# A change to a kernel

A Trainium2 kernel in Tile. Each change is traced through the code before it is run; then its result is given, and at the end why.

## The inputs

From the reference program:

~~~python
D_MODEL = 2048
BATCH = 1
SEQ = 256
DEPTH = 1
MEM_LEN = 256
EPS = 1e-6
POOL_WINDOWS = (2, 4, 8, 16)
POOL_GROUP_DIM = D_MODEL // 8
POOL_DIM = POOL_GROUP_DIM * len(POOL_WINDOWS)
HGRN_DK = 128
HGRN_DV = 128
HGRN_HEADS = D_MODEL // 256
HGRN_DIM = HGRN_HEADS * HGRN_DK
MIX_DIM = POOL_DIM + HGRN_DIM
IN_DIM = POOL_DIM + 4 * HGRN_DIM
CHUNK = 64
XATTN_HEADS = 4
XATTN_HEAD_DIM = D_MODEL // XATTN_HEADS
N_GROUPS = 4
EXPERTS_PER_GROUP = 4
N_EXPERTS = N_GROUPS * EXPERTS_PER_GROUP
TOP_K_INNER = 2
D_EXPERT = D_MODEL // 4
kernel_name = "hybrid_pool_hgrn2_memxattn_hmoe"
_drawn_inputs = setup_inputs
def setup_inputs(seed: int = 0) -> dict:
    key = jax.random.key(seed)
    ks = jax.random.split(key, 24)
    f32 = jnp.float32
    def nrm(k, shape, scale):
        return jax.random.normal(k, shape, f32) * scale
    def gain(k, shape):
        return 1.0 + 0.02 * jax.random.normal(k, shape, f32)
    return {
        "x": nrm(ks[0], (BATCH, SEQ, D_MODEL), 1.0),
        "mem": nrm(ks[1], (BATCH, MEM_LEN, D_MODEL), 1.0),
        "norm_mix": gain(ks[2], (DEPTH, D_MODEL)),
        "w_in": nrm(ks[3], (DEPTH, D_MODEL, IN_DIM), D_MODEL ** -0.5),
        "pool_w": nrm(ks[4], (DEPTH, len(POOL_WINDOWS), POOL_GROUP_DIM, POOL_GROUP_DIM), POOL_GROUP_DIM ** -0.5),
        "pool_scale": gain(ks[5], (DEPTH, POOL_DIM)),
        "hgrn_lb_logits": nrm(ks[6], (DEPTH + 1, HGRN_DIM), 0.5),
        "hgrn_norm": gain(ks[7], (DEPTH, HGRN_DV)),
        "w_out": nrm(ks[8], (DEPTH, MIX_DIM, D_MODEL), MIX_DIM ** -0.5),
        "norm_xattn": gain(ks[9], (DEPTH, D_MODEL)),
        "norm_mem": gain(ks[10], (DEPTH, D_MODEL)),
        "xattn_wq": nrm(ks[11], (DEPTH, D_MODEL, D_MODEL), D_MODEL ** -0.5),
        "xattn_wk": nrm(ks[12], (DEPTH, D_MODEL, D_MODEL), D_MODEL ** -0.5),
        "xattn_wv": nrm(ks[13], (DEPTH, D_MODEL, D_MODEL), D_MODEL ** -0.5),
        "xattn_wo": nrm(ks[14], (DEPTH, D_MODEL, D_MODEL), D_MODEL ** -0.5),
        "norm_ffn": gain(ks[15], (DEPTH, D_MODEL)),
        "router_group": nrm(ks[16], (DEPTH, D_MODEL, N_GROUPS), D_MODEL ** -0.5),
        "router_expert": nrm(ks[17], (DEPTH, D_MODEL, N_EXPERTS), D_MODEL ** -0.5),
        "w_gate": nrm(ks[18], (DEPTH, N_EXPERTS, D_MODEL, D_EXPERT), D_MODEL ** -0.5),
        "w_up": nrm(ks[19], (DEPTH, N_EXPERTS, D_MODEL, D_EXPERT), D_MODEL ** -0.5),
        "w_down": nrm(ks[20], (DEPTH, N_EXPERTS, D_EXPERT, D_MODEL), D_EXPERT ** -0.5),
        "norm_final": gain(ks[21], (D_MODEL,)),
    }
def setup_inputs(seed=0):
    import zlib
    import numpy as np
    out = dict(_drawn_inputs(seed))
    spreads = {}
    factors = {'norm_mix': 2.831,
     'pool_scale': 3.425,
     'hgrn_norm': 3.231,
     'norm_xattn': 4.833,
     'norm_mem': 8.0,
     'norm_ffn': 3.733,
     'norm_final': 2.759}
    for name, (base, spread) in spreads.items():
        noise = np.random.default_rng([zlib.crc32(name.encode()), seed]).standard_normal(out[name].shape)
        drawn = base * np.exp(spread * noise) if base else spread * noise
        out[name] = __import__('jax').numpy.asarray(drawn.astype(out[name].dtype))
    for name, factor in factors.items():
        out[name] = (out[name] * factor).astype(out[name].dtype)
    return out
~~~

## The kernel

This version passes the check below. Parts that the changes do not touch are left out, as marked.

~~~python
import math
from contextlib import ExitStack
import concourse.bass as bass
import concourse.tile as tile
from concourse import mybir
from concourse._compat import with_exitstack
F32 = mybir.dt.float32
F32R = mybir.dt.float32r
I32 = mybir.dt.int32
I8 = mybir.dt.int8
AF = mybir.ActivationFunctionType
OP = mybir.AluOpType
AX = mybir.AxisListType
PSUM = bass.MemoryType.PSUM
D, T, KT, HEADS, DF, NE = 2048, 256, 16, 8, 512, 16
EPS = 1e-6
WINDOWS = (2, 4, 8, 16)
LEVELS = (2, 4, 8, 16, 32, 64, 128)
CAP = 64
WARM = 6
R1, R1B, R2, RAW = 5, 1, 2, 6
SLOTS = R1 + R1B + 1 + R2 + 1
TWO63 = float(2.0 ** 63)
TINY = float(2.0 ** -60)
LAST = (slice(0, 256), slice(256, 384), slice(384, 512))
C_ID, C_ONES, C_IOTA, C_TRI, C_LOW, C_SEL, C_LEV = 0, 128, 256, 320, 448, 464, 484
C_END = C_LEV + 64 * len(LEVELS)
V_MIX, V_XA, V_MEM, V_FFN, V_FIN, V_PS, V_LB0, V_LB1, V_HN, V_END = 0, 16, 32, 48, 64, 80, 88, 96, 104, 105
@with_exitstack
def tile_layer(ctx, tc, a, out, dbg=None):
    nc = tc.nc
    V, S, G, PE, SY = nc.vector, nc.scalar, nc.gpsimd, nc.tensor, nc.sync
    mm = PE.matmul
    def f(ap):
        return ap.bitcast(F32)
    consts = ctx.enter_context(tc.tile_pool(name="consts", bufs=1))
    stat = ctx.enter_context(tc.tile_pool(name="stat", bufs=1))
    raw = ctx.enter_context(tc.tile_pool(name="raw", bufs=4))
    raws = [0]
    dense = ctx.enter_context(ExitStack())
    wp = dense.enter_context(tc.tile_pool(name="wp", bufs=3))
    act2 = dense.enter_context(tc.tile_pool(name="act2", bufs=8))
    dst = dense.enter_context(tc.tile_pool(name="dst", bufs=1))
    half1 = dense.enter_context(ExitStack())
    act1 = half1.enter_context(tc.tile_pool(name="act1", bufs=8))
    attv = dense.enter_context(ExitStack())
    kvv = attv.enter_context(tc.tile_pool(name="kvv", bufs=4))
    wx = attv.enter_context(tc.tile_pool(name="wx", bufs=2))
    kvk = attv.enter_context(tc.tile_pool(name="kvk", bufs=4))
    actB = attv.enter_context(tc.tile_pool(name="actB", bufs=KT))
    pmm = dense.enter_context(tc.tile_pool(name="pmm", bufs=4, space=PSUM))
    psm = dense.enter_context(tc.tile_pool(name="psm", bufs=4, space=PSUM))
    ctx.enter_context(tc.manual_schedule(engines={mybir.EngineType.SP, mybir.EngineType.PE}))
    now, due = [0], []
    def at(d, fn):
        due.append((now[0] + d, len(due), fn))
    def step():
        now[0] += 1
        while True:
            ready = sorted((x for x in due if x[0] <= now[0]), key=lambda x: x[:2])
            if not ready:
                return
            i = due.index(ready[0])
            due[i] = (math.inf,) + due[i][1:]
            ready[0][2]()
    def flush():
        while any(x[0] < math.inf for x in due):
            step()
    pieces, state = [], {"dma": 0, "split": 0}
    rawt, hil = {}, {}
    def add_pieces(ap, order=None):
        i = len(pieces)
        for n in order or range(ap.shape[0]):
            pieces.append(ap[n])
        return i
    def raw_tile():
        n = raws[0] % RAW
        raws[0] += 1
        if n < 4:
            return raw.tile([128, 1024], F32, name="raw")
        return raw.tile([128, 1024], F32, name="rx", bufs=2)
    def load_raw(ap):
        t = raw_tile()
        SY.dma_start(t, ap)
        return t
    def load(n):
        while state["dma"] <= min(n, len(pieces) - 1):
            i = state["dma"]
            rawt[i] = load_raw(pieces[i])
            state["dma"] += 1
    def split_ap(pool, src):
        hi = pool.tile([128, 1024], F32R, name="wh")
        lo = pool.tile([128, 1024], F32R, name="wl")
        S.activation(hi, src, AF.Copy)
        state["ins"] = V.tensor_tensor(lo, src, f(hi), op=OP.subtract).ins
        return hi, lo
    AHEAD = 2
    def weights(i):
        while state["split"] <= min(i + AHEAD, len(pieces) - 1):
            s = state["split"]
            load(s + RAW - 2)
            hil[s] = split_ap(wp, rawt.pop(s))
            state["split"] += 1
        return hil.pop(i)
    def act_tile(pool):
        return pool.tile([128, 2, T], F32R, name="act")
    def actA(kt):
        return act1 if kt < 8 else act2
    def act_scaled(dst, src, col):
        S.activation(dst[:, 0], src, AF.Copy, scale=col)
        V.scalar_tensor_tensor(dst[:, 1], src, col, f(dst[:, 0]), op0=OP.mult, op1=OP.subtract)
    def act_plain(dst, src):
        S.activation(dst[:, 0], src, AF.Copy)
        V.tensor_tensor(dst[:, 1], src, f(dst[:, 0]), op=OP.subtract)
    def mm_tile(w=512):
        return pmm.tile([128, 512], F32, name="mm")[:, :w]
    def sm_tile(w=T):
        return psm.tile([128, 512], F32, name="sm")[:, :w]
    def half_t(ps, i, xs, h, first, last):
        step()
        hi, lo = weights(i)
        for k in range(8):
            sl = slice(128 * k, 128 * k + 128)
            x = xs[8 * h + k]
            mm(ps, hi[:, sl], x.rearrange("p a t -> p (a t)"), start=first and k == 0, stop=False)
        for k in range(8):
            mm(ps[:, :T], lo[:, 128 * k:128 * k + 128], xs[8 * h + k][:, 0], start=False, stop=last and k == 7)
    def joined(dst, ps):
        V.tensor_reduce(dst, ps.rearrange("p (a t) -> p t a", a=2), AX.X, OP.add)
    def proj_t(i0, xs):
        ps = mm_tile()
        for h in range(2):
            half_t(ps, i0 + h, xs, h, h == 0, h == 1)
        return ps
    def proj_n(i0, xs):
        ps = [mm_tile() for _ in range(2)]
# ... lines 137 to 149 left out
    def inv_rms(dst, ps, n):
        S.activation(dst, ps, AF.Ln, bias=eps, scale=1.0 / n)
        S.activation(dst, dst, AF.Exp, scale=-0.5)
    def rms_bcast(dst, sq):
        ps = sm_tile()
        mm(ps, ones, sq, start=True, stop=True)
        inv_rms(dst, ps, D)
    def rms_cols(dst, *sqs):
        ps = sm_tile(2)
        for t in range(2):
            for i, sq in enumerate(sqs):
                mm(ps[:, t:t + 1], sq[:, 128 * t:128 * t + 128], ones[:, :1], start=i == 0,
                   stop=i == len(sqs) - 1)
        inv_rms(dst, ps, D)
    def add_sq(sq, src, kt):
        t = sq if kt == 0 else dst.tile([128, T], F32, name="sqt", bufs=2)
        G.tensor_tensor(t, src, src, op=OP.mult)
        if kt:
            G.tensor_tensor(sq, sq, t, op=OP.add)
    def out_order(n_first):
        o = [(j, 1) for j in range(n_first)] + [(j, 0) for j in range(n_first)]
        return o + [(j, h) for j in range(n_first, KT) for h in (0, 1)]
# ... lines 172 to 181 left out
    vec = consts.tile([128, V_END], F32, name="vec")
# ... lines 183 to 185 left out
    tok = firsts.enter_context(tc.tile_pool(name="tok", bufs=4))
    zero = firsts.enter_context(tc.tile_pool(name="zero", bufs=1)).tile([128, T], F32, name="zero")
    G.memset(zero, 0.0)
    idle = sm_tile()
    for i in range(WARM):
        mm(idle, zero[:, :128], zero, start=True, stop=True)
    def load_tokens(ap):
        t = tok.tile([128, 1024], F32, name="tok")
        SY.dma_start(t, ap)
        return t
    load(0)
    mt = [load_tokens(a["memT"][0])]
    mt.append(load_tokens(a["memT"][1]))
    load(1)
    mt += [load_tokens(a["memT"][c]) for c in (2, 3)]
    load(3)
    lbv = consts.tile([128, 16], F32, name="lbv")
    SY.dma_start(lbv, a["vec"][:, V_LB0:V_LB0 + 16])
    cst = consts.tile([128, C_TRI], F32, name="cst")
    SY.dma_start(cst, a["cst"][:, :C_TRI])
    ident, ones = cst[:, C_ID:C_ID + 128], cst[:, C_ONES:C_ONES + 128]
    iota = cst[:, C_IOTA:C_IOTA + 64]
    eps = consts.tile([128, 1], F32, name="eps")
    V.memset(eps, EPS)
    def normed(pool, load_c, gain, sq):
        xs, held = [], {}
        def src(kt):
            c, k = divmod(kt, 4)
            if k == 0 and c not in held:
                held[c] = load_c(c)
            return held[c][:, 256 * k:256 * k + 256]
        def job(kt):
            x = act_tile(pool(kt))
            act_scaled(x, src(kt), vec[:, gain + kt:gain + kt + 1])
            xs.append(x)
        return (xs, [lambda kt=kt: job(kt) for kt in range(KT)],
                [lambda kt=kt: add_sq(sq, src(kt), kt) for kt in range(KT)])
    def stats(name):
        return (dst.tile([128, T], F32, name=name + "b"), dst.tile([128, 2], F32, name=name + "c"))
    sqm = dst.tile([128, T], F32, name="sqx")
    rmb, rmc = stats("rm")
    m1, jobs, squares = normed(lambda kt: actB, lambda c: mt[c], V_MEM, sqm)
    hil[0] = [wp.tile([128, 1024], F32R, name=n) for n in ("wh", "wl")]
    S.activation(hil[0][0], rawt[0], AF.Copy)
    for j in jobs[:8]:
        j()
    V.tensor_tensor(hil[0][1], rawt.pop(0), f(hil[0][0]), op=OP.subtract)
    state["split"] = 1
    head = [mm_tile() for _ in range(2)]
    half_t(head[0], i_k, m1, 0, True, False)
    for j in jobs[8:]:
        j()
    half_t(head[1], i_k + 1, m1, 0, True, False)
    mark = stat.tile([128, 1], F32, name="mark")
    first = f(hil[3][1])[:, :1]
    late = G.tensor_tensor(mark, first, first, op=OP.mult)
    def behind(j):
        with tc.issue_after(late.ins):
            j()
    for kt, j in enumerate(squares):
        at(2 + kt // 2, lambda j=j: behind(j))
    at(18, lambda: (rms_bcast(rmb, sqm), rms_cols(rmc, sqm)))
    half_t(head[0], i_k + 2, m1, 1, False, True)
    half_t(head[1], i_k + 3, m1, 1, False, True)
    sqx = dst.tile([128, T], F32, name="sqx")
    r1b = dst.tile([128, T], F32, name="r1b")
    h1, xt = [], {}
    def square(kt):
        c, k = divmod(kt, 4)
        if k == 0:
            xt[c] = load_tokens(a["xP"][c])
        add_sq(sqx, xt[c][:, 256 * k:256 * k + 256], kt)
    def normal(kt):
        c, k = divmod(kt, 4)
        x = act_tile(actA(kt))
        n = dst.tile([128, T], F32, name="sqt", bufs=2)
        V.scalar_tensor_tensor(n, xt[c][:, 256 * k:256 * k + 256], vec[:, V_MIX + kt:V_MIX + kt + 1], r1b,
                               op0=OP.mult, op1=OP.mult)
        S.activation(x[:, 0], n, AF.Copy)
        V.tensor_tensor(x[:, 1], n, f(x[:, 0]), op=OP.subtract)
        h1.append(x)
    for kt in range(KT):
        at(14 + kt, lambda kt=kt: square(kt))
    at(33, lambda: rms_bcast(r1b, sqx))
    kts = [None] * 4
    for j in range(KT):
        if j % 4 == 0:
            kts[j // 4] = kvk.tile([128, 1024], F32, name="kk")
        ps = head[j] if j < 2 else proj_t(i_k + 2 * j, m1)
# ... lines 275 to 279 left out
    for b in range(4):
        v = kvv.tile([128, 1024], F32, name="vv")
        ps = proj_n(i_vv + 8 * b, m1)
        for t in range(2):
            S.activation(v[:, 512 * t:512 * t + 512], ps[t], AF.Copy, scale=rmc[:, t:t + 1])
        vts.append(v)
    firsts.close()
    lbt = consts.tile([128, 5, 8], F32, name="lbt")
# ... lines 288 to 302 left out
    hv = mixers.enter_context(tc.tile_pool(name="hv", bufs=1, side="right"))
    v_nat = hv.tile([128, 2, 1024], F32, name="v_nat")
    hg = mixers.enter_context(tc.tile_pool(name="hg", bufs=1))
    lev = hg.tile([128, len(LEVELS) * 64], I8, name="lev")
    lev_raw = raw_tile()[:, :len(LEVELS) * 64]
    SY.dma_start(lev_raw, a["cst"][:, C_LEV:])
    V.tensor_copy(lev, lev_raw)
    for b in range(2):
        ps = proj_n(i_v + 8 * b, h1)
        for t in range(2):
            S.activation(v_nat[:, t, 512 * b:512 * b + 512], ps[t], AF.Copy)
    def sigmoid(dst, src):
        S.activation(dst, src, AF.Exp, scale=-1.0)
        V.tensor_scalar(dst, dst, TWO63, 1.0, op0=OP.min, op1=OP.add)
        S.activation(dst, dst, AF.Ln)
        S.activation(dst, dst, AF.Exp, scale=-1.0)
    def one(name, bufs):
        return hg.tile([128, T], F32, name=name, bufs=bufs)
    def hgrn_head(h):
        base = i_h + 6 * h
        kq = hg.tile([128, 2, T], F32, name="kq", bufs=2)
        ps = proj_t(base, h1)
# ... lines 325 to 332 left out
        for t in range(2):
            ts = slice(128 * t, 128 * t + 128)
            V.tensor_tensor_scan(ca[:, ts], ones, sg[:, ts], 0.0, OP.mult, OP.add)
        ps = proj_t(base + 2, h1)
        x = one("pre", 3)
# ... lines 338 to 343 left out
        ps = proj_t(base + 4, h1)
# ... lines 345 to 347 left out
        sigmoid(sg, x)
        V.scalar_tensor_tensor(gate, sg, vec[:, V_HN:V_HN + 1], x, op0=OP.mult, op1=OP.mult)
    def hgrn_mix(h, kq, ca, gate):
        sc = hg.tile([128, 3, 128], F32, name="sc", bufs=2)
        diag = sc[:, 0:3:2]
        def two(ap):
            return ap.rearrange("p (t n) -> p t n", t=2)
        def self_score():
            ps = sm_tile()
            for t in range(2):
                ts = slice(128 * t, 128 * t + 128)
                mm(ps[:, ts], kq[:, 0, ts], kq[:, 1, ts], start=True, stop=True)
            V.tensor_tensor(diag, two(ps), ident[:, None, :].to_broadcast([128, 2, 128]), op=OP.mult)
        xls = {}
        def scaled(li):
            e, xl = one("e", 4), one("xl", 6)
            xls[li] = xl
            if li == len(LEVELS):
                V.tensor_tensor(e[:, :128], ca[:, 127:128].to_broadcast([128, 128]), ca[:, :128], op=OP.subtract)
                S.activation(e[:, :128], e[:, :128], AF.Exp)
# ... lines 368 to 371 left out
            B = LEVELS[li]
            nb, hb = T // B, B // 2
            av, ev, xv = (t.rearrange("p (n b) -> p n b", b=B) for t in (ca, e, xl))
            V.tensor_tensor(ev, av, av[:, :, hb - 1:hb].to_broadcast([128, nb, B]), op=OP.subtract)
            S.activation(ev[:, :, :hb], ev[:, :, :hb], AF.Exp, scale=-1.0)
            S.activation(ev[:, :, hb:], ev[:, :, hb:], AF.Exp)
            for s in range(2):
# ... lines 379 to 381 left out
        def late(ap, B):
            if len(ap.shape) == 3:
                return ap.rearrange("p t (n b) -> p t n b", b=B)[:, :, :, B // 2:]
            return ap.rearrange("p (n b) -> p n b", b=B)[:, :, B // 2:]
        def score4(li):
            four = sm_tile(512)
            pss = [(i, four[:, 128 * (i - li):128 * (i - li) + 128]) for i in range(li, li + 4)]
            for i, ps in pss:
                xl = xls.pop(i)
                if i == len(LEVELS):
                    mm(ps, xl[:, :128], xl[:, 128:], start=True, stop=True)
                    continue
                B = LEVELS[i]
                for t in range(2):
                    ts = slice(128 * t, 128 * t + 128)
                    mm(ps[:, 64 * t:64 * t + 64].rearrange("p (n b) -> p n b", b=B // 2), xl[:, ts], late(xl[:, ts], B),
                       start=True, stop=True)
            for i, ps in pss:
                if i == len(LEVELS):
                    S.activation(sc[:, 1], ps, AF.Copy)
                    continue
                h2 = LEVELS[i] // 2
# ... lines 404 to 407 left out
        def value():
            vs = slice(128 * h, 128 * h + 128)
            po = sm_tile()
            mm(po, v_nat[:, 0, vs], sc[:, 0:2].rearrange("p a b -> p (a b)"), start=True, stop=False)
            mm(po[:, 128:], v_nat[:, 1, vs], sc[:, 2], start=False, stop=True)
            sq = one("post", 3)
            S.activation(sq, po, AF.Square)
            hold.update(po=po, sq=sq)
        def norm():
            pr = sm_tile()
            mm(pr, ones, hold["sq"], start=True, stop=True)
            r = one("post", 3)
            inv_rms(r, pr, 128)
            G.tensor_tensor(r, r, gate, op=OP.mult)
            o = one("post", 3)
            V.tensor_tensor(o, hold["po"], r, op=OP.mult)
            m = act_tile(actB)
            act_plain(m, o)
            mix[8 + h] = m
        at(5, self_score)
        for li in range(len(LEVELS) + 1):
            at(1 + li // 2, lambda li=li: scaled(li))
            if li % 4 == 0:
# ... lines 431 to 436 left out
    def pool_load(b):
        bands[b] = split_ap(wx, load_raw(a["pool"][2 * b]))[0].rearrange("p (w t n) -> p w t n", w=2, t=2)
    def pool_load2(b):
        pws[b] = split_ap(wx, load_raw(a["pool"][2 * b + 1]))
    pls = {}
    def pool_mean(g):
# ... lines 443 to 446 left out
        for c in range(2):
# ... lines 448 to 454 left out
            ph = hg.tile([128, T], F32R, name="xl", bufs=6)
            pw = hg.tile([128, T], F32R, name="e", bufs=4)
            S.activation(ph, pf, AF.Copy)
            V.tensor_tensor(pw, pf, f(ph), op=OP.subtract)
            pls[g].append((ph, pw))
    def pool_map(g):
        b, w = divmod(g, 2)
        hi, lo = pws[b]
        for d in range(2):
# ... lines 464 to 472 left out
            j = 2 * g + d
            act_scaled(m, ps, vec[:, V_PS + j:V_PS + j + 1])
            mix[j] = m
    def means(b):
        pool_mean(2 * b)
        pool_mean(2 * b + 1)
    def maps(b):
        pool_map(2 * b)
        pool_map(2 * b + 1)
# ... lines 482 to 484 left out
        ps = proj_n(i_u + 8 * b, h1)
# ... lines 486 to 498 left out
    def added(j, ps):
        for o in (0, T):
            V.tensor_tensor(xT[:, j], xT[:, j], ps[:, o:o + T], op=OP.add)
    sq2 = dst.tile([128, T], F32, name="sqx")
    h2 = []
    op, finish = {}, []
    for n, (j, h) in enumerate(o_order):
# ... lines 506 to 509 left out
        if n == 4:
            assert not any(x[0] < math.inf for x in due)
            mixers.close()
            keep = ctx.enter_context(tc.tile_pool(name="keep", bufs=1, side="right"))
            xT = keep.tile([128, KT, T], F32, name="xT")
            for c in range(4):
                SY.dma_start(xT[:, 4 * c:4 * c + 4].rearrange("p k t -> p (k t)"), a["xP"][c])
        if not first:
            finish.append(j)
        while xT is not None and finish:
            jj = finish.pop(0)
            ps = op[jj]
            added(jj, ps)
            x = act_tile(actA(jj))
            act_scaled(x, xT[:, jj], vec[:, V_XA + jj:V_XA + jj + 1])
            h2.append(x)
            add_sq(sq2, xT[:, jj], jj)
    atts = attv.enter_context(ExitStack())
    att = atts.enter_context(tc.tile_pool(name="attn", bufs=1))
    r2c = dst.tile([128, 2], F32, name="r2c")
    def q_scale():
        rms_cols(r2c, sq2)
        V.tensor_scalar(r2c, r2c, 512.0 ** -0.5, None, op0=OP.mult)
    at(4, q_scale)
    sm = [att.tile([128, 4, T], F32, name=f"sm{t}") for t in range(2)]
    red = att.tile([128, 2, 4, 4], F32, name="red")
    ksp, vsp, pTs, qts = {}, {}, {}, {}
    def k_split(h):
        ksp[h] = split_ap(wx, kts[h])
    def v_split(h):
        vsp[h] = split_ap(wx, vts[h])
    def scores(h):
        hi, lo = ksp[h]
        for t in range(2):
# ... lines 544 to 555 left out
            V.tensor_scalar(c[0], c[0], r2c[:, t:t + 1], -1.0, op0=OP.mult, op1=OP.mult)
            S.activation(s, s, AF.Exp, bias=c[0], scale=r2c[:, t:t + 1], accum_out=c[1])
            V.reciprocal(c[2], c[1])
            V.tensor_scalar(s, s, c[2], None, op0=OP.mult)
    def turn(h):
        pT = psm.tile([128, 2, T], F32, name="sm")
        for t in range(2):
            for m in range(2):
                PE.transpose(pT[:, m, 128 * t:128 * t + 128], sm[t][:, h, 128 * m:128 * m + 128], ident)
        p = att.tile([128, 2, 2, T], F32R, name="pT", bufs=2)
        S.activation(p[:, 0], pT, AF.Copy)
        V.tensor_tensor(p[:, 1], pT, f(p[:, 0]), op=OP.subtract)
        pTs[h] = p
    o2 = []
    def values(h):
        p = pTs[h]
        hi, lo = vsp[h]
        for j in range(4):
# ... lines 574 to 580 left out
            act_plain(x, ps)
            o2.append(x)
    k_split(0)
    for h in range(4):
        qts[h] = []
        for j in range(4):
            ps = proj_t(i_q + 2 * (4 * h + j), h2)
            q = act_tile(actB)
            qf = dst.tile([128, T], F32, name="sqt", bufs=2)
            joined(qf, ps)
            act_plain(q, qf)
            qts[h].append(q)
        if h < 3:
            at(2, lambda h=h: scores(h))
# ... lines 595 to 599 left out
    values(0)
    v_split(1)
    scores(3)
    v_split(2)
    values(1)
    at(1, lambda: v_split(3))
    at(2, lambda: turn(2))
    at(3, lambda: (values(2), turn(3)))
    at(4, lambda: values(3))
    order = []
    for g in range(NE // 4):
        for q in range(4):
            order += [a[n][p, q] for p in (2 * g, 2 * g + 1) for n in ("w_gate", "w_up")]
        order += [a["w_down"][p, c] for p in (2 * g, 2 * g + 1) for c in range(4)]
    rings, parts, units, taken = {}, [0], [], [0]
    slots = [0]
    def slot():
        n = slots[0] % SLOTS
        slots[0] += 1
        if n == R1 + R1B:
            return [raw.tile([128, 1024], F32, name="raw") for _ in range(4)], None
        if n == SLOTS - 1:
            t = keep.tile([128, KT, T], F32, name="xT").rearrange("p k t -> p (k t)")
        else:
            r = "ring1" if n < R1 else "ring1b" if n < R1 + R1B else "ring2"
            t = rings[r].tile([128, 4096], F32, name="wpiece")
        return [t[:, 1024 * i:1024 * i + 1024] for i in range(4)], t
    def fetch(n, halves=False):
        while parts[0] < min(n, 2 * len(order)):
            i, h = divmod(parts[0], 2)
            parts[0] += 1
            if h == 0:
                units.append(slot())
            quarters, whole = units[i]
            if i == len(order) - 1:
                if h == 1:
                    for c in LAST:
                        SY.dma_start(whole[:, 8 * c.start:8 * c.stop], a["w_last"][:, 8 * c.start:8 * c.stop])
            elif whole is None:
                for j in (2 * h, 2 * h + 1):
                    SY.dma_start(quarters[j].rearrange("p (k n) -> p k n", n=512),
                                 order[i][:, h, 2 * (j % 2):2 * (j % 2) + 2])
            elif halves:
                SY.dma_start(whole[:, 2048 * h:2048 * h + 2048].rearrange("p (k n) -> p k n", n=512), order[i][:, h])
            elif h == 0:
                SY.dma_start(whole.rearrange("p (s k n) -> p s k n", s=2, n=512), order[i])
    def unit():
        i = taken[0]
        taken[0] += 1
        fetch(2 * i + 2)
        quarters = units[i][0]
        if i == len(order) - 1:
            whole = units[i][1]
            return lambda s, k, c: whole[:, 8 * c.start:8 * c.stop].rearrange("p (i n) -> p i n", i=8)[:, 4 * s + k]
        return lambda s, k: quarters[2 * s + k // 2][:, 512 * (k % 2):512 * (k % 2) + 512]
    sq3 = dst.tile([128, T], F32, name="sqx")
    def group_logits(g):
        for c in range(4):
            mm(pl4[32 * c:32 * c + 32], rtg[:, 4 * g + c], xT[:, 4 * g + c], start=g == 0, stop=g == 2)
    def fold_logits():
        S.activation(l4, pl4, AF.Copy)
        for t in range(2):
            mm(pl[:, t], l4[:, 128 * t:128 * t + 128], sel, start=t == 0, stop=False, skip_group_check=True)
    def logits(j):
        for t in range(2):
            mm(pl[:, t], xT[:, j, 128 * t:128 * t + 128], rtg[:, j, :20], start=False, stop=j == KT - 1,
               skip_group_check=True)
    def to_rows(j, pt=None):
        pt = sm_tile() if pt is None else pt
        for t in range(2):
            ts = slice(128 * t, 128 * t + 128)
            PE.transpose(pt[:, ts], xT[:, j, ts], ident)
        S.activation(hn[:, :, 128 * j:128 * j + 128], pt.rearrange("p (t n) -> p t n", t=2), AF.Copy)
    opened = None
    for n, (j, h) in enumerate(wo_order):
        ps = mm_tile()
        half_t(ps, i_wo + n, o2, h, True, True)
        added(j, ps)
        if opened is None and len(o2) == KT:
            attv.close()
            hnp = ctx.enter_context(tc.tile_pool(name="hnp", bufs=1, side="right"))
            hn = hnp.tile([128, 2, D], F32, name="hn")
            rt = ctx.enter_context(tc.tile_pool(name="route", bufs=1, side="right"))
            rings["ring1"] = ctx.enter_context(tc.tile_pool(name="ring1", bufs=R1, side="right", reuse_waits="tile"))
            dr = ctx.enter_context(tc.tile_pool(name="dr", bufs=1, space=bass.MemoryType.DRAM))
            xs = dr.tile([128, KT, T], F32, name="xs")
            opened = n
        if n == KT - 1:
            half1.close()
            rings["ring1b"] = ctx.enter_context(tc.tile_pool(name="ring1b", bufs=R1B, side="right", reuse_waits="tile"))
        if n == KT + 1:
            rtd = dense.enter_context(tc.tile_pool(name="rtd", bufs=1))
            rtr = rtd.tile([128, KT, 20], F32, name="rtr")
            SY.dma_start(rtr.rearrange("p k n -> p (k n)"), a["rt"])
            rtg = rtd.tile([128, KT, 32], F32, name="rtg")
            G.memset(rtg, 0.0)
            V.tensor_tensor(rtg[:, :, :20], rtr, vec[:, V_FFN:V_FFN + KT, None].to_broadcast([128, KT, 20]),
                            op=OP.mult)
            trior = dst.tile([128, 256], F32R, name="rmb")
            cst2 = rtd.tile([128, C_LEV - C_TRI], F32, name="cst2")
            SY.dma_start(cst2, a["cst"][:, C_TRI:C_LEV])
            low, sel = cst2[:, 128:144], cst2[:, 144:164]
            S.activation(trior[:, :128], ones, AF.Copy)
            S.activation(trior[:, 128:], cst2[:, :128], AF.Copy)
            l4 = dst.tile([128, T], F32, name="r1b")
            pl4 = sm_tile()
            pl = sm_tile(40).rearrange("p (t n) -> p t n", t=2)
        if h == 1:
            if j % 2 and j < KT - 1:
                at(2, lambda j=j: SY.dma_start(xs[:, j - 1:j + 1], xT[:, j - 1:j + 1]))
            if j < KT - 1:
# ... lines 711 to 718 left out
            else:
                sql = dst.tile([128, T], F32, name="sqt", bufs=2)
                S.activation(sql, xT[:, j], AF.Square)
        if opened is not None:
            early = min(1 + 3 * (n - opened + 1) // 7, 2 * R1 if n <= KT else 2 * (R1 + R1B))
            fetch(early if n < 2 * KT - 3 else 2 * (R1 + R1B) + 2, halves=True)
    flush()
    logits(KT - 1)
    r3c = stat.tile([128, 2], F32, name="r3c")
# ... lines 728 to 732 left out
    sets = rt.tile([128, 10, 4], F32, name="sets")
    V.tensor_copy(sets, pl.rearrange("p t (s e) -> p (t s) e", e=4))
    gt, eq = (rtd.tile([128, 10, 4, 4], F32, name=n) for n in ("gt", "eq"))
# ... lines 736 to 740 left out
    place = rt.tile([128, 2, 5, 4], F32, name="place")
    V.tensor_reduce(place.rearrange("p t s e -> p (t s) e"), gt, AX.X, OP.add)
    ohg = rt.tile([128, 2, 4], F32, name="ohg")
    V.tensor_scalar(ohg, place[:, :, 0], 0.0, None, op0=OP.is_equal)
    pe = place[:, :, 1:5]
    def each(ap):
        return ap[:, :, :, None].to_broadcast([128, 2, 4, 4])
    mask = rtd.tile([128, 2, 4, 4], F32R, name="mask")
# ... lines 749 to 751 left out
    pk = sm_tile(32)
    mm(pk, tri_r, masks, start=True, stop=False, skip_group_check=True)
    mm(pk[:, 16:], ones_r, masks[:, :16], start=False, stop=True, skip_group_check=True)
    pos = rt.tile([128, 2, NE], F32, name="pos")
    placed = V.scalar_tensor_tensor(pos.rearrange("p t e -> p (t e)"), pk, 1.0, f(masks), op0=OP.add, op1=OP.mult)
    pn = sm_tile(16)
    mm(pn, ones_r, masks[:, :16], start=True, stop=False)
    mm(pn, ones_r, masks[:, 16:], start=False, stop=True)
    for j in range(8, KT):
        to_rows(j)
    most, mosti = rt.tile([128, 1], F32, name="most"), rt.tile([128, 1], I32, name="mosti")
# ... lines 763 to 766 left out
    def rows_split(q, i):
        t = raw.tile([128, 2, 2, 256], F32R, name="rx", bufs=2)
        o = 512 * q + 256 * i
        src = hn[:, :, o:o + 256]
        S.activation(t[:, 0], src, AF.Copy)
        V.tensor_tensor(t[:, 1], src, f(t[:, 0]), op=OP.subtract)
        return t
    with tc.high_priority(), tc.issue_after(masked.ins):
        firsts2 = [rows_split(0, i) for i in range(2)]
    def weights_of():
        scratch, used = ew.tile([128, 512], F32, name="yl"), [0]
        def small(n):
            used[0] += n
            return scratch[:, used[0] - n:used[0]]
# ... lines 781 to 790 left out
        for t in range(2):
            r = r3c[:, t:t + 1]
            S.activation(eg[:, t], val[:, 5 * t], AF.Exp, scale=r, accum_out=pg[:, t:t + 1])
            S.activation(c2[:, t], two[:, t, 1:], AF.Exp, scale=r)
        V.tensor_scalar(c1, c2, 1.0, None, op0=OP.add)
        V.tensor_tensor(c1, c1, pg[:, :, None].to_broadcast([128, 2, 4]), op=OP.mult)
# ... lines 797 to 799 left out
        comb, more = rt.tile([128, 2, NE], F32, name="comb"), small(32).rearrange("p (t g e) -> p t g e", t=2, g=4)
# ... lines 801 to 803 left out
        V.tensor_tensor(c4, c4, more, op=OP.add)
        return comb
    rings["ring2"] = ctx.enter_context(tc.tile_pool(name="ring2", bufs=R2, reuse_waits="tile"))
    ew = ctx.enter_context(tc.tile_pool(name="ew", bufs=1, reuse_waits="tile"))
    pgu = ctx.enter_context(tc.tile_pool(name="pgu", bufs=4, space=PSUM, reuse_waits="tile"))
    pdn = ctx.enter_context(tc.tile_pool(name="pdn", bufs=2, space=PSUM, reuse_waits="tile"))
    pms = ctx.enter_context(tc.tile_pool(name="pms", bufs=2, space=PSUM, reuse_waits="tile"))
    fetch(2 * (SLOTS - 1))
    SY.dma_start(xs[:, KT - 2:], xT[:, KT - 2:])
    fetch(2 * SLOTS)
    HS = (slice(0, 64), slice(64, 128))
    ssq = rt.tile([128, 2, 6], F32, name="ssq")
    def square_sum(t, i, c):
        junk = ew.tile([128, DF], F32, name="sg", bufs=2)[:, :c.stop - c.start]
        S.activation(junk, hn[:, t, c], AF.Square, accum_out=ssq[:, t, i:i + 1])
    def gain_rows(quarters):
        for c in range(4):
            d = quarters[2 + c % 2][:, :512].rearrange("p (k n) -> p k n", n=128)
            for k in range(4):
                S.activation(d[:, k], ident, AF.Copy, scale=vec[:, V_FIN + 4 * c + k:V_FIN + 4 * c + k + 1])
            ps = pgu.tile([128, 512], F32, name="gu")
            mm(ps, ones, d.rearrange("p k n -> p (k n)"), start=True, stop=True)
            S.activation(quarters[c // 2][:, 512 * (c % 2):512 * (c % 2) + 512], ps, AF.Copy)
        return [quarters[c // 2][:, 512 * (c % 2):512 * (c % 2) + 512] for c in range(4)]
    def gains(c):
        for t in range(2):
            G.tensor_tensor(fo[:, t, 512 * c:512 * c + 512], hn[:, t, 512 * c:512 * c + 512], gain[c], op=OP.mult)
    def final_norm(fo, gain, n, gained):
        tot, r = (rt.tile([128, 2], F32, name=x, bufs=2) for x in ("tot", "fin"))
        V.tensor_reduce(tot, ssq[:, :, :n], AX.X, OP.add)
        inv_rms(r, tot, D)
        for t, c, e in ((0, 0, S), (1, 2, V), (0, 1, S), (0, 2, V), (0, 3, V), (1, 0, S), (1, 3, V), (1, 1, V)):
            o, x, rc = fo[:, t, 512 * c:512 * c + 512], hn[:, t, 512 * c:512 * c + 512], r[:, t:t + 1]
            if c not in gained:
                V.scalar_tensor_tensor(o, x, rc, gain[c], op0=OP.mult, op1=OP.mult)
            elif e is S:
                S.activation(o, o, AF.Copy, scale=rc)
            else:
                V.tensor_scalar(o, o, rc, None, op0=OP.mult)
            SY.dma_start(out[:, t, 512 * c:512 * c + 512], o)
    def onehot(g):
        oh = ew.tile([128, 2, 256], F32R, name="oh")
        for t in range(2):
            V.tensor_tensor(oh[:, t].rearrange("p (s n) -> p s n", s=4),
                            iota[:, None, :].to_broadcast([128, 4, 64]),
                            pos[:, t, 4 * g:4 * g + 4, None].to_broadcast([128, 4, 64]), op=OP.is_equal)
        return oh
    def gather(h, q, i, oh, hl=None):
        hl = hl or rows_split(q, i)
        ps = pms.tile([128, 2, 256], F32, name="ms")
        for j in range(2):
            sl = slice(128 * j, 128 * j + 128)
            for n in range(4):
                t, part = divmod(n, 2)
                mm(ps[:, j], hl[:, part, t, sl], oh[:, t], start=n == 0, stop=n == 3)
        k = V_FFN + 4 * q + 2 * i
        V.tensor_tensor(h[:, 2 * i:2 * i + 2], ps, vec[:, k:k + 2, None].to_broadcast([128, 2, 256]), op=OP.mult)
    def slots_of(g, b, oh):
        cw = pms.tile([128, 512], F32, name="ms")
# ... lines 863 to 866 left out
        cwt = rt.tile([128, 3], F32, name="cwt", bufs=4)
        V.tensor_copy(cwt[:, 0:2], cw[:, 0:2])
        V.tensor_scalar(cwt[:, 2:3], cw[:, 1:2], -1.0, None, op0=OP.mult)
        pt = pms.tile([128, 4, 128], F32, name="ms")
        for t in range(2):
            PE.transpose(pt[:, t], f(oh[:, t, 128 * b:128 * b + 128]), ident)
        ocT = ew.tile([128, T], F32R, name="ocT", bufs=2)
        V.tensor_copy(ocT, pt[:, 0:2].rearrange("p a b -> p (a b)"))
        return cwt, ocT
    def hidden(pg, pu, cwt):
        sg = ew.tile([128, DF], F32, name="sg", bufs=2)
        S.activation(sg, pg, AF.Exp, scale=cwt[:, 2:3])
        V.tensor_scalar(sg, sg, TWO63, 1.0, op0=OP.min, op1=OP.add)
        S.activation(sg, sg, AF.Ln)
        S.activation(sg, sg, AF.Exp, scale=-1.0)
        V.scalar_tensor_tensor(sg, pg, cwt[:, 1:2], sg, op0=OP.mult, op1=OP.mult)
        V.scalar_tensor_tensor(sg, pu, cwt[:, 1:2], sg, op0=OP.mult, op1=OP.mult)
        return sg
    def new_h():
        return ew.tile([128, 4, 256], F32, name="hgT", bufs=2)
    def scatter(ocT, last, c, cols, yh, yl):
        w = cols.stop - cols.start
        n = 1 if w == 512 else 2
        o = 512 * c + cols.start
        for t0 in range(0, 2, n):
            ps = pms.tile([128, 512], F32, name="ms")[:, :n * w].rearrange("p (t n) -> p t n", t=n)
            for i in range(n):
                to = ocT[:, 128 * (t0 + i):128 * (t0 + i) + 128]
                mm(ps[:, i], to, yh, start=True, stop=False)
                mm(ps[:, i], to, yl, start=False, stop=True)
            x = hn[:, t0:t0 + n, o:o + w]
            V.tensor_tensor(x, x, ps, op=OP.add)
            if last:
                for t in range(t0, t0 + n):
                    square_sum(t, sums[c, cols.start], slice(o, o + w))
    sums = {k: i for i, k in enumerate([(0, 0), (1, 0), (2, 0)] + [(3, c.start) for c in LAST])}
    with tc.issue_after(placed.ins):
        oh = onehot(0)
    hs = {0: new_h()}
    for i in range(2):
        gather(hs[0], 0, i, oh, firsts2[i])
    comb = weights_of()
    cr = rt.tile([128, 2, NE, 2], F32, name="cr")
    V.tensor_copy(cr[:, :, :, 0], comb)
    V.tensor_copy(cr[:, :, :, 1], r3c[:, :, None].to_broadcast([128, 2, NE]))
    before = []
    for g in range(NE // 4):
        acc = [[pgu.tile([128, 512], F32, name="gu") for _ in range(2)] for _ in range(2)]
        sgs = [None, None]
        for q in range(4):
            h = hs.pop(q)
            more = [] if q == 3 or q + 1 in hs else [0, 1]
            if more:
                hs[q + 1] = new_h()
            for b in range(2):
                for ps in acc[b]:
                    w = unit()
                    for k in range(4):
                        kt = 4 * q + k
                        for s in range(2):
                            o = 128 * b + 64 * s
                            mm(ps[HS[s]], h[:, k, o:o + 64], w(s, k), start=kt == 0, stop=kt == KT - 1)
                    if before:
                        scatter(*before.pop())
                    if more:
                        gather(hs[q + 1], q + 1, more.pop(0), oh)
                if q == 3:
                    sgs[b] = hidden(*acc[b], places[b][0])
            if q == 2:
                places = [slots_of(g, b, oh) for b in range(2)]
        more = []
        if g < NE // 4 - 1:
            oh = onehot(g + 1)
            more = [(q, i) for q in range(2) for i in range(2)]
        def gather_next():
            if more:
                q, i = more.pop(0)
                if i == 0:
                    hs[q] = new_h()
                gather(hs[q], q, i, oh)
        def turned(b, pool, name):
            pt = pms.tile([128, 4, 128], F32, name="ms")
            for k in range(4):
                PE.transpose(pt[:, k], sgs[b][:, 128 * k:128 * k + 128], ident)
            hT = pool.tile([128, 1024] if name == "hgT" else [128, 512], F32, name=name, bufs=2)
            hT = hT[:, :512].rearrange("p (a b) -> p a b", a=4)
            S.activation(hT, pt, AF.Copy)
            return hT
        end = g == NE // 4 - 1
        hT = turned(0, ew, "sg")
        for b in range(2):
            last = end and b == 1
            cwt, ocT = places[b]
            gather_next()
            if end and b == 0:
                fetch(2 * len(order))
                gain = gain_rows(slot()[0])
                fo = slot()[1].rearrange("p (t n) -> p t n", t=2)
            for c in range(4):
                w = unit()
                for cols in LAST if last and c == 3 else (slice(0, 512),):
                    ps = pdn.tile([128, 512], F32, name="dn")[:, cols]
                    for k in range(4):
                        for s in range(2):
                            mm(ps[HS[s]], hT[:, k, HS[s]], w(s, k, cols) if last and c == 3 else w(s, k),
                               start=k == 0, stop=k == 3)
                    if before:
                        scatter(*before.pop())
                    if last and 0 < c < 3:
                        gains(c - 1)
                    if last and c == 3 and cols.start == 0:
                        gains(2)
                    if cols.start == 256:
                        yh, yl = (ew.tile([128, 1024], F32R, name="hgT", bufs=2)[:, cols] for _ in range(2))
                    else:
                        yh, yl = (ew.tile([128, 512], F32R, name=n)[:, cols] for n in ("yh", "yl"))
                    S.activation(yh, ps, AF.Copy, scale=cwt[:, 0:1])
                    V.scalar_tensor_tensor(yl, ps, cwt[:, 0:1], f(yh), op0=OP.mult, op1=OP.subtract)
                    before.append((ocT, last, c, cols, yh, yl))
                    if c == 1 and not last:
                        gather_next()
                if b == 0 and c == (2 if end else 3):
                    hT1 = turned(1, ew, "hgT" if end else "sg")
            hT = hT1
    scatter(*before.pop())
    final_norm(fo, gain, 6, (0, 1, 2))
    def overflow():
        co = rt.tile([128, 2, NE], F32, name="ohr")
        V.tensor_scalar(co, pos, float(CAP) + 0.5, None, op0=OP.is_gt)
        V.tensor_tensor(co, co, comb, op=OP.mult)
        cd = dr.tile([NE // 2, 2, T], F32, name="cd")
        cT = ew.tile([16, T], F32, name="yh")
        for t in range(2):
            ps = pms.tile([128, 512], F32, name="ms")
            PE.transpose(ps[:16, :128], co[:, t], ident)
            V.tensor_copy(cT[:, 128 * t:128 * t + 128], ps[:16, :128])
        SY.dma_start(cd.rearrange("a b t -> (a b) t"), cT)
        h8 = rings["ring1"].tile([128, 4096], F32, name="wpiece").rearrange("p (k t) -> p k t", t=T)
        SY.dma_start(h8, xs)
        ps = pgu.tile([128, 512], F32, name="gu")[:, :T]
        for kt in range(KT):
            sq = ew.tile([128, T], F32, name="sg", bufs=2)
            S.activation(sq, h8[:, kt], AF.Square)
            mm(ps, ones, sq, start=kt == 0, stop=kt == KT - 1)
        r3b = ew.tile([128, T], F32, name="yl")
        inv_rms(r3b, ps, D)
        hT = [h8[:, kt] for kt in range(KT)]
        for kt, h in enumerate(hT):
            V.scalar_tensor_tensor(h, h, vec[:, V_FFN + kt:V_FFN + kt + 1], r3b, op0=OP.mult, op1=OP.mult)
        with tc.For_i(0, NE // 2, 1) as e:
            def w8(name, q, s):
                t = rings["ring1"].tile([128, 4096], F32, name="wpiece").rearrange("p (q k n) -> p q k n", q=2, k=4)
                for i in range(2):
                    SY.dma_start(t[:, i], a[name][bass.ds(e, 1), q + i, :, s].rearrange("o p k f -> (o p) k f"))
                return [t[:, 0], t[:, 1]]
            for s in range(2):
                cb = ew.tile([128, T], F32, name="ocT", bufs=2)
                SY.dma_start(cb, cd[bass.ds(e, 1), s].partition_broadcast(128))
                hd = [raw.tile([128, 1024], F32, name="raw")[:, :512].rearrange("p (k t) -> p k t", t=T)
                      for _ in range(2)]
                for name in ("w_gate", "w_up"):
                    ws = w8(name, 0, s) + w8(name, 2, s)
                    for ft in range(4):
                        ps = pms.tile([128, 512], F32, name="ms")[:, :T]
# ... lines 1031 to 1034 left out
                        if name == "w_gate":
                            sg = ew.tile([128, T], F32, name="sg", bufs=2)
# ... lines 1037 to 1040 left out
                            V.tensor_tensor(h, h, ps, op=OP.mult)
                for c in range(4):
                    if c % 2 == 0:
                        wd = w8("w_down", c, s)
                    w = wd[c % 2]
                    for t in range(2):
                        ps = pms.tile([128, 512], F32, name="ms")
                        for k in range(4):
                            mm(ps, hd[k // 2][:, k % 2, 128 * t:128 * t + 128], w[:, k], start=k == 0, stop=k == 3)
                        x = hn[:, t, 512 * c:512 * c + 512]
                        V.tensor_tensor(x, x, ps, op=OP.add)
        for t in range(2):
            for c in range(4):
                square_sum(t, c, slice(512 * c, 512 * c + 512))
        whole = rings["ring1"].tile([128, 4096], F32, name="wpiece")
        rows = gain_rows([raw.tile([128, 1024], F32, name="raw") for _ in range(4)])
        final_norm(whole.rearrange("p (t n) -> p t n", t=2), rows, 4, ())
    nmost = nc.values_load(mosti[0:1, 0:1], min_val=0, max_val=T)
    with tc.If(nmost > CAP):
        overflow()
def _constants():
    import numpy as np
    i = np.arange(128)
    cst = np.zeros((128, C_END), np.float32)
    cst[:, C_ID:C_ID + 128] = np.eye(128)
    cst[:, C_ONES:C_ONES + 128] = 1.0
    cst[:, C_TRI:C_TRI + 128] = i[:, None] < i[None, :]
    cst[:, C_IOTA:C_IOTA + 64] = np.arange(1, 65)[None]
    e = np.arange(4)
    cst[:, C_LOW:C_LOW + 16] = (e[None, :] < e[:, None]).reshape(1, 16)
    cst[:, C_SEL:C_SEL + 20] = i[:, None] % 32 == np.arange(20)[None]
# ... lines 1072 to 1085 left out
def _still(w):
    import numpy as np
    k, n = w.shape
    return np.ascontiguousarray(
        w.reshape(2, 8, 128, n // 128, 128).transpose(3, 0, 2, 1, 4)).reshape(n // 64, 128, 1024)
def _moving(w):
    import numpy as np
    k, n = w.shape
    return np.ascontiguousarray(
        w.reshape(8, 2, 128, n // 512, 512).transpose(3, 0, 2, 1, 4)).reshape(n // 64, 128, 1024)
def _arrays(inp):
    import numpy as np
    A = {k: np.asarray(v) for k, v in inp.items()}
    def cols(g):
        return g.reshape(-1, 128).T
# ... lines 1101 to 1105 left out
    rt = rt.reshape(KT, 128, 20).transpose(1, 0, 2).reshape(128, KT * 20)
    vec = np.concatenate([cols(A["norm_mix"][0]), cols(A["norm_xattn"][0]), cols(A["norm_mem"][0]),
                          cols(A["norm_ffn"][0]), cols(A["norm_final"]), cols(A["pool_scale"][0]),
                          cols(A["hgrn_lb_logits"][0]), cols(A["hgrn_lb_logits"][1]),
                          cols(A["hgrn_norm"][0])], 1)
    cst, band, icnt = _constants()
    pw = A["pool_w"][0].reshape(2, 2, 2, 128, 256).transpose(0, 3, 1, 2, 4).reshape(2, 128, 1024)
    r = {"xP": x, "vec": vec, "rt": rt, "cst": cst, "pool": np.stack([band, pw], 1).reshape(4, 128, 1024), "icnt": icnt, "memT": m,
         "w_u": _moving(w_in[:, :1024]), "w_i": _moving(w_in[:, 3072:4096]), "w_h": _still(w_h),
         "w_k": _still(A["xattn_wk"][0]), "w_out": _still(A["w_out"][0]), "w_q": _still(A["xattn_wq"][0]),
         "w_v": _moving(A["xattn_wv"][0]), "w_o": _still(A["xattn_wo"][0]),
         "w_gate": A["w_gate"][0].reshape(NE // 2, 2, 4, 4, 128, DF).transpose(0, 2, 4, 1, 3, 5),
         "w_up": A["w_up"][0].reshape(NE // 2, 2, 4, 4, 128, DF).transpose(0, 2, 4, 1, 3, 5),
         "w_down": A["w_down"][0].reshape(NE // 2, 2, 4, 128, 4, 512).transpose(0, 4, 3, 1, 2, 5)}
    wl = r["w_down"][-1, 3].reshape(128, 8, 512)
    r["w_last"] = np.concatenate([wl[:, :, c].reshape(128, -1) for c in LAST], 1)
    return {k: np.ascontiguousarray(v) for k, v in r.items()}
def kernel(**inputs):
# ... lines 1124 to 1128 left out
    aps = {k[3:-5]: nc.dram_tensor(k, v.shape, mybir.dt.from_np(v.dtype), kind="ExternalInput").ap()
           for k, v in arrays.items()}
    out = nc.dram_tensor("out_0_dram", (128, 2, D), F32, kind="ExternalOutput").ap()
# ... lines 1132 to 1137 left out
~~~

## The check

Each version is built for the chip and then run in the instruction-level simulator with its race detector on. The run must end, and the outputs must be finite and agree with the reference within bounds. A version can fail by a data race, a semaphore race, a deadlock, NaN or inf, wrong values, a read of memory that it has not written, or a refusal by the build. The simulator fills memory that was never written with NaN and refuses most reads of bytes that still belong to an earlier tile. Tile gives a tile its slot at its first write; tiles of one tag take their slots in the order in which the code first writes them, while other ready work may be reordered; a deadlock over slots is found when the kernel is built.

## Change 1, to the kernel above

~~~diff
--- before.py
+++ after.py
@@ -816,15 +816,15 @@
     def square_sum(t, i, c):
         junk = ew.tile([128, DF], F32, name="sg", bufs=2)[:, :c.stop - c.start]
         S.activation(junk, hn[:, t, c], AF.Square, accum_out=ssq[:, t, i:i + 1])
-    def gain_rows(quarters):
-        for c in range(4):
-            d = quarters[2 + c % 2][:, :512].rearrange("p (k n) -> p k n", n=128)
-            for k in range(4):
-                S.activation(d[:, k], ident, AF.Copy, scale=vec[:, V_FIN + 4 * c + k:V_FIN + 4 * c + k + 1])
-            ps = pgu.tile([128, 512], F32, name="gu")
-            mm(ps, ones, d.rearrange("p k n -> p (k n)"), start=True, stop=True)
-            S.activation(quarters[c // 2][:, 512 * (c % 2):512 * (c % 2) + 512], ps, AF.Copy)
-        return [quarters[c // 2][:, 512 * (c % 2):512 * (c % 2) + 512] for c in range(4)]
+    def gain_rows(c, quarters):
+        d = quarters[2 + c % 2][:, :512].rearrange("p (k n) -> p k n", n=128)
+        for k in range(4):
+            S.activation(d[:, k], ident, AF.Copy, scale=vec[:, V_FIN + 4 * c + k:V_FIN + 4 * c + k + 1])
+        ps = pdn.tile([128, 512], F32, name="dn")
+        mm(ps, ones, d.rearrange("p k n -> p (k n)"), start=True, stop=True)
+        g = quarters[c // 2][:, 512 * (c % 2):512 * (c % 2) + 512]
+        S.activation(g, ps, AF.Copy)
+        return g
     def gains(c):
         for t in range(2):
             G.tensor_tensor(fo[:, t, 512 * c:512 * c + 512], hn[:, t, 512 * c:512 * c + 512], gain[c], op=OP.mult)
@@ -909,7 +909,7 @@
     cr = rt.tile([128, 2, NE, 2], F32, name="cr")
     V.tensor_copy(cr[:, :, :, 0], comb)
     V.tensor_copy(cr[:, :, :, 1], r3c[:, :, None].to_broadcast([128, 2, NE]))
-    before = []
+    before, gain = [], None
     for g in range(NE // 4):
         acc = [[pgu.tile([128, 512], F32, name="gu") for _ in range(2)] for _ in range(2)]
         sgs = [None, None]
@@ -930,6 +930,12 @@
                         scatter(*before.pop())
                     if more:
                         gather(hs[q + 1], q + 1, more.pop(0), oh)
+                    if g == NE // 4 - 1 and taken[0] % SLOTS == R1 + R1B and gain is None:
+                        spare = slot()[0]
+                        fo = slot()[1].rearrange("p (t n) -> p t n", t=2)
+                        gain = []
+                    if g == NE // 4 - 1 and q == 3:
+                        gain.append(gain_rows(len(gain), spare))
                 if q == 3:
                     sgs[b] = hidden(*acc[b], places[b][0])
             if q == 2:
@@ -958,10 +964,6 @@
             last = end and b == 1
             cwt, ocT = places[b]
             gather_next()
-            if end and b == 0:
-                fetch(2 * len(order))
-                gain = gain_rows(slot()[0])
-                fo = slot()[1].rearrange("p (t n) -> p t n", t=2)
             for c in range(4):
                 w = unit()
                 for cols in LAST if last and c == 3 else (slice(0, 512),):
@@ -1053,7 +1055,8 @@
             for c in range(4):
                 square_sum(t, c, slice(512 * c, 512 * c + 512))
         whole = rings["ring1"].tile([128, 4096], F32, name="wpiece")
-        rows = gain_rows([raw.tile([128, 1024], F32, name="raw") for _ in range(4)])
+        quarters = [raw.tile([128, 1024], F32, name="raw") for _ in range(4)]
+        rows = [gain_rows(c, quarters) for c in range(4)]
         final_norm(whole.rearrange("p (t n) -> p t n", t=2), rows, 4, ())
     nmost = nc.values_load(mosti[0:1, 0:1], min_val=0, max_val=T)
     with tc.If(nmost > CAP):
~~~

### Trace

1. Hunks in order.
 (a) `gain_rows(c, quarters)` builds one 512-column gain block per call. Scratch is `quarters[2 + c % 2]`, the result goes to `quarters[c // 2]`, and PSUM moves from `pgu`/"gu" to `pdn`/"dn" (bufs 2).
 (b) `before, gain = [], None`: a name only.
 (c) In the gate/up loop of the last group, two `slot()` calls when `taken[0] % SLOTS == R1 + R1B`, setting `spare` and `fo`. In q == 3, `gain.append(gain_rows(len(gain), spare))`.
 (d) Removes `fetch(2 * len(order))`, the old `gain_rows(slot()[0])` and the old `fo` from the down phase.
 (e) `overflow` takes four `raw` tiles and calls `gain_rows` four times.

2. Ring arithmetic. SLOTS = 5 + 1 + 1 + 2 + 1 = 10. A slot counter mod 10 of 0..4 is ring1, 5 is ring1b, 6 is four `raw` tiles, 7 and 8 are ring2, 9 is the "xT" tag of `keep`. `order` has 4 × (16 + 8) = 96 units. `fetch(2 * SLOTS)` takes counters 0..9. After that `unit()` with index i calls `fetch(2 * i + 2)`, which creates units up to i only. So before the change unit i has counter i, and the two late calls got counters 96 (raw) and 97 (ring2).

3. When does the new condition fire? Group 3 starts with `taken[0]` = 72. After the fourth unit `taken[0]` is 76, and 76 % 10 = 6, at q = 0, b = 1, second `ps`. Units 0..75 exist, so `slots[0]` is 76. The first `slot()` gives 76 % 10 = 6: four raw tiles, `spare`. The second gives 77 % 10 = 7: a ring2 tile, `fo`. `gain` becomes `[]`, so the condition does not fire again at 86. Neither call takes a None where a tile is needed.

4. Effect on later units. The counter is now 78, so unit i ≥ 76 has counter i + 2. Unit 76 is ring2 (8), unit 77 is "xT" (9), units 78..82 are ring1, unit 83 ring1b, unit 84 raw (86), units 85 and 86 ring2, 87 "xT", 88..92 ring1, 93 ring1b, 94 raw (96), 95 ring2 (97). Does the last unit still have a `whole`? Its counter mod 10 is 7, so `whole` is a ring2 tile and `SY.dma_start(whole[:, 8 * c.start:8 * c.stop], ...)` is legal. That closes.

5. ring2 (bufs 2): could `fo` block it? `fo` is declared at counter 77, but its first write is in `gains(0)`, in the last down phase at c = 1 (unit 93). A tile takes its slot at the first write, so units 76, 85 and 86 pass through ring2 without it. `fo` then takes the slot of 85 or 86, both long consumed, and unit 95 takes the other. No cycle here.

6. The raw tag (bufs 4): who writes first? `spare` is declared at counter 76 and not written then. In q = 3 the first unit is 72 + 12 = 84. `unit()` issues its four DMAs into raw tiles first, after unit 66's tiles are released. Its matmuls follow in the code, and only then comes `gain_rows(0, spare)`. Scratch `quarters[2]` and result `quarters[0]` take slots that unit 84 frees. Call 1 (unit 85) writes `quarters[3]` and the other half of `quarters[0]`. Call 2 (unit 86) rewrites `quarters[2]` and writes `quarters[1]`. Call 3 (unit 87) rewrites `quarters[3]` and fills `quarters[1]`. After unit 87 all four raw slots belong to `spare`. All matmuls of unit 84 precede call 0 on the PE queue, so this part proceeds.

7. PSUM for those calls: "dn" tiles have two slots and the gate/up phase uses none; the group 2 down tiles are consumed by `yh` and `yl`. Each `mm(ps, ones, ...)` is a closed group with start and stop in its own tile, so it cannot clear bits of the open accumulations in the "gu" tiles, and two live tiles do not share a bank. The activation into `g` reads PSUM on the Scalar engine, which is allowed. `d` is written over all 512 columns before the read. Nothing wrong here.

8. Next user of raw: unit 94, i = 94 = 88 + 6, which is b = 1, c = 2 of the last down phase. `fetch(190)` calls `slot()` with counter 96, giving four new raw tiles, and issues
 `SY.dma_start(quarters[j].rearrange(...), order[i][:, h, ...])` for j = 0..3. Four slots are needed. `spare[2]` and `spare[3]` were last read by the gain matmuls, so two can be freed. The other two must come from `spare[0]` and `spare[1]`.

9. When are those released? `spare[1]` holds gain[2] and gain[3]. gain[3] is read only in `final_norm(fo, gain, 6, (0, 1, 2))`, because c = 3 is not in `gained`. `final_norm` reads `ssq`, whose last entries come from `square_sum` after the scatters of units 94 and 95. `spare[0]` holds gain[0] and gain[1]. gain[1] is read by `gains(c - 1)` at c = 2, which is coded after unit 94's matmuls and after the scatter of c = 1. That scatter's matmuls also follow unit 94's on the PE queue, which is scheduled manually in code order.

10. The cycle with numbers: unit 94's fourth DMA waits for the release of `spare[1]`; that release waits for `final_norm`; `final_norm` waits for `ssq[:, t, 2]` and later entries; those wait for the down matmuls of unit 94, `mm(ps[HS[s]], hT[:, k, HS[s]], w(s, k), ...)`; and at s = 1, k = 2 and 3 they read `quarters[3]` of unit 94, the destination of that fourth DMA. The third DMA closes a second cycle through `spare[0]`. Could another raw slot exist? The pool is created with `bufs=4`; the "rx" tag is separate with its own 2 slots. Could Tile write unit 94 earlier than `spare`? First writes of one tag keep code order, and the gain calls at units 84..87 come before unit 94. The cycle stands on every schedule.

11. In the old order this did not occur: units 86 and earlier held raw, unit 96 did not exist, and counter 96 was `spare` itself, the last holder before `overflow`.

12. Remaining places. The removed `fetch(2 * len(order))` only moved the code position of SP DMAs; `unit()` at i = 95 calls `fetch(192)`, so both halves of unit 95, including the `w_last` copies, are still emitted before its reads. In `overflow`, `rows` receives four blocks in the same layout, and its raw tiles come after `hd` is consumed. `gain` is a four-element list before `gains(0)`, since q = 3 has exactly four units.

13. Weighing: nothing computes a wrong value or reads unwritten bytes. The certain fault is the slot cycle on the raw tag, because shifting by two made unit 94 a raw unit while the gain blocks keep at least two of its four slots. A slot cycle is found as the kernel is built, ahead of any numerical comparison. The forecast is a deadlock.

Verdict before the run: it deadlocks (chance of passing: 3 in 100).

### Result

The version deadlocked.

~~~text
DeadlockException: Deadlock detected!
Tile raw_9888 (needed by I-9892, InstDMACopy from kernel.py::640) is waiting for a slot of tag 'raw' (without tag= or offset=, a tile's tag is its name) of pool 'raw' (bufs=4); all of that tag's slots are held by raw_9483, raw_9484, raw_9886, raw_9887.
If the tiles on a line above must be live at the same time, raise bufs= for their tag or give some of them another tag.
  line 1135, in kernel: with tile.TileContext(nc) as tc:
~~~

## Trying a fix

Steps 8 to 10 found it. The message names the third DMA's cycle: raw_9888 is unit 94's `quarters[2]`, raw_9886 and raw_9887 its first two, and raw_9483 and raw_9484 `spare[0]` and `spare[1]`. Unit 94 must come from slots that hold no gain blocks.

~~~diff
--- before.py
+++ after.py
@@ -966,4 +966,6 @@
             gather_next()
             for c in range(4):
+                if last and c == 2:
+                    slots[0] += 2
                 w = unit()
                 for cols in LAST if last and c == 3 else (slice(0, 512),):
~~~

Before unit 94 the counter goes from 96 to 98. Unit 94 then uses ring2, in the slot beside `fo`, whose first write in `gains(0)` comes earlier, and unit 95 uses "xT", free after unit 87, with a `whole` for `w_last`. No unit takes raw after `spare`. The risk is a slot order on ring2 or a fault behind this deadlock; the printed order shows neither, so passing is likely. Chance of passing: 88 in 100.

The patched version passed the check.

The run confirms that no slot cycle is left; the patched version was not run on a chip. The patch cures the fault for the check. The forecast's "No unit takes raw after `spare`" is to be read by first writes: unit 84 takes raw after `spare` is declared, but before its first write. What is given up is little: unit 94 leaves raw. The literal 2 holds only for these counts. The result does not show whether `overflow` ran.

## Why change 1 failed

The deciding rule is that a slot is held until its tile's last reader is done, so a tile that this reader depends on cannot wait for that slot. It comes from Tile and the message. Before the change the four raw tiles for the gain blocks had counter 96, after all 96 units, so no unit asked for raw slots once the gain blocks were in them.

On a chip. The build stops while the instructions are being ordered, so no program exists and nothing reaches a chip.

The trace in hindsight. Steps 8 to 10 decided it. The recount agrees: 96 units, the two calls at 76 and 77, unit 84 at counter 86, unit 94 at 96, unit 95 at 97, and `fetch(190)` for unit 94.

Step 10 leads with the fourth copy and gives the third as a second cycle; the third was the first to stick. The result settles the doubt whether another raw slot could exist: all four are held. Step 12's word on `overflow` rested partly on left-out lines, and the results do not show that this branch ran. The trace named no second fault, and the patched version met none in the check.

To carry over. When a change takes a slot from a rotating counter earlier than before, recount the slot class of every later unit up to the last, and check that its tag still has enough slots for it, not counting those that hold data read only after that unit's own matmuls.
